# A change to a kernel

A Trainium2 kernel in Tile for eight cores. Each change is traced through the code before it is run; then its result is given, and at the end why.

## The inputs

From the reference program:

~~~python
D_MODEL = 1024
BATCH = 1
SEQ = 512
DEPTH = 2
CHUNK = 64
N_EVEN = (DEPTH + 1) // 2
N_ODD = DEPTH // 2
D_MIX = D_MODEL
D_A = D_MIX // 2
A_HEADS = 8
A_HEAD_DIM = D_A // A_HEADS
A_CONV = 4
LRU_C = 8.0
D_B = D_MIX // 2
B_GROUPS = 8
B_GROUP_DIM = D_B // B_GROUPS
SGU_BLOCK = 128
N_HEADS = 16
HEAD_DIM = D_MODEL // N_HEADS
N_PREV_CHUNKS = 8
BAND = (N_PREV_CHUNKS + 1) * CHUNK
MAX_REL = 256
N_REL = 2 * MAX_REL + 1
D_FF = 2752
FFN_CONV = 3
EPS = 1e-6
NEG_INF = -1e30
kernel_name = "hybrid_rglru_sgu_bandattn_convffn"
~~~

The reference program's inputs, by name, type and shape, before any split over the cores:

~~~text
x: bfloat16 [1, 512, 1024]
norm_ab: bfloat16 [1, 1024]
w_in_ab: bfloat16 [1, 1024, 2048]
lru_conv_w: bfloat16 [1, 4, 512]
lru_conv_b: bfloat16 [1, 512]
lru_gate_r_w: bfloat16 [1, 8, 64, 64]
lru_gate_r_b: bfloat16 [1, 512]
lru_gate_i_w: bfloat16 [1, 8, 64, 64]
lru_gate_i_b: bfloat16 [1, 512]
lru_lambda: bfloat16 [1, 512]
sgu_ln_g: bfloat16 [1, 512]
sgu_ln_b: bfloat16 [1, 512]
sgu_w: bfloat16 [1, 8, 128, 128]
sgu_b: bfloat16 [1, 8, 128]
w_out_ab: bfloat16 [1, 1024, 1024]
norm_attn: bfloat16 [1, 1024]
w_qkv: bfloat16 [1, 1024, 3072]
rel_bias: bfloat16 [1, 16, 513]
w_o: bfloat16 [1, 1024, 1024]
norm_ffn: bfloat16 [2, 1024]
ffn_w_up: bfloat16 [2, 1024, 5504]
ffn_conv_w: bfloat16 [2, 3, 5504]
ffn_conv_b: bfloat16 [2, 5504]
ffn_w_down: bfloat16 [2, 2752, 1024]
norm_final: bfloat16 [1024]
~~~

## The kernel

This version passes the check below. Parts that the changes do not touch are left out, as marked.

~~~python
from concourse import mybir
import concourse.bass as bass
from concourse.masks import make_identity
ALL8 = ("core_a", "core_b", "hbm")
GROUPS = [list(range(8))]
PIECES = [(0, 256), (256, 512)]
T = 512
KT = 8
FF = 344
FFT = [128, 128, 88]
PAD = 4
LRU_C = 8.0
EPS = 1e-6
BF = mybir.dt.bfloat16
F16 = mybir.dt.float16
F32 = mybir.dt.float32
F32R = mybir.dt.float32r
I32 = mybir.dt.int32
AF = mybir.ActivationFunctionType
ALU = mybir.AluOpType
AX = mybir.AxisListType
def input_shard_spec():
    return {
        "lru_conv_w": (None, None, ALL8),
        "lru_conv_b": (None, ALL8),
        "lru_gate_r_w": (None, ALL8, None, None),
        "lru_gate_r_b": (None, ALL8),
        "lru_gate_i_w": (None, ALL8, None, None),
        "lru_gate_i_b": (None, ALL8),
        "lru_lambda": (None, ALL8),
        "sgu_ln_g": (None, ALL8),
        "sgu_ln_b": (None, ALL8),
        "sgu_w": (None, ALL8, None, None),
        "sgu_b": (None, ALL8, None),
        "w_out_ab": (None, None, ALL8),
        "norm_attn": (None, ALL8),
        "rel_bias": (None, ALL8, None),
        "w_o": (None, None, ALL8),
        "norm_ffn": (None, ALL8),
        "ffn_w_down": (None, None, ALL8),
        "norm_final": (ALL8,),
    }
class K:
    def __init__(self, tc, ins, outs):
        self.tc = tc
        self.nc = tc.nc
        self.ins = {k: v[:] for k, v in ins.items()}
        self.out = outs[0]
    def rstd(self, out, ms):
        self.nc.gpsimd.tensor_tensor(out, ms, self.powc[:, 0:1].broadcast_to(list(ms.shape)), ALU.pow)
    def row_diag(self, j, rstd):
        nt = (PIECES[j][1] - PIECES[j][0]) // 128
        dg = self.work.tile([128, nt, 128], F32R, tag="dg", name="dg")
        for t in range(nt):
            self.nc.vector.tensor_scalar(dg[:, t, :], self.ident[:], rstd[:, t : t + 1], None, ALU.mult)
        return dg
    def row_bcast(self, rb, j, dg):
        nc = self.nc
        s, e = PIECES[j]
        n = e - s
        psb = self.ps.tile([128, n], F32, tag="misc", bufs=2, name="psb")
        for t in range(n // 128):
            nc.tensor.matmul(
                psb[:, t * 128 : (t + 1) * 128], lhsT=self.ones_r[:], rhs=dg[:, t, :], start=True, stop=True
            )
        nc.scalar.copy(rb[:, PAD + s : PAD + e], psb[:])
    def load(self):
        nc, ins = self.nc, self.ins
        W = self.wpool
        dma = nc.sync.dma_start
        x = ins["x"][0]
        self.xin = W.tile([128, 4, 1024], BF, name="xin")
        self.w_in = W.tile([128, KT, 256], BF, name="w_in")
        self.w_in16 = W.tile([128, KT, 256], F16, name="w_in16")
        self.w_out = W.tile([128, KT, 128], BF, name="w_out")
        self.w_o = W.tile([128, KT, 128], BF, name="w_o")
        self.w_qkv = W.tile([128, KT, 3, 128], BF, name="w_qkv")
        self.w_up = [W.tile([128, KT, 2, FF], BF, name=f"w_up{l}") for l in range(2)]
        self.w_dn = [W.tile([128, 3, KT, 128], BF, name=f"w_dn{l}") for l in range(2)]
        self.xs = W.tile([128, 4, 128], BF, name="xs")
        self.prA = W.tile([8, 128], BF, name="prA")
        self.prN = W.tile([8, 128], BF, name="prN")
        self.prB = W.tile([52, 128], BF, name="prB")
        self.gates = W.tile([65, 2, 64], BF, name="gates")
        self.sguw = W.tile([128, 128], BF, name="sguw")
        self.bsrow = W.tile([1, 128], BF, name="bsrow")
        self.lnb_b = W.tile([128, 64], BF, name="lnb_b")
        self.relraw = W.tile([2, 513], BF, name="relraw")
        self.reltab = W.tile([2, 640], BF, name="reltab")
        self.relr = W.tile([128, 2, 512], BF, name="relr")
        self.relw = W.tile([128, 2, 512], BF, name="relw")
        prA, prB = self.prA, self.prB
        adma = nc.scalar.dma_start
        nc.vector.memset(prA[:], 0.0)
        nc.vector.memset(prB[:], 0.0)
        for t in range(4):
            adma(out=self.xin[:, t, :], in_=x[t * 128 : (t + 1) * 128, :])
        dma(out=self.prN[:], in_=ins["norm_ab"][0].rearrange("(k p) -> k p", p=128))
        dma(out=prA[0:4, 0:64], in_=ins["lru_conv_w"][0])
        dma(out=prA[4:5, 0:64], in_=ins["lru_conv_b"])
        dma(out=prA[5:6, 0:64], in_=ins["lru_lambda"])
        dma(out=prA[6:7, 64:128], in_=ins["sgu_ln_g"])
        pid = nc.sync.partition_id()
        self.pid = pid
        wi = ins["w_in_ab"][0]
        for g, src in ((3, 3), (0, 0), (1, 2), (2, 1)):
            dma(
                out=self.w_in[:, :, g * 64 : (g + 1) * 64],
                in_=wi[:, bass.ds(pid * 64 + 512 * src, 64)].rearrange("(t p) c -> p t c", p=128),
            )
        g = nc.gpsimd.dma_start
        g(out=self.gates[0:64, 0, :], in_=ins["lru_gate_r_w"][0, 0])
        g(out=self.gates[0:64, 1, :], in_=ins["lru_gate_i_w"][0, 0])
        g(out=self.gates[64:65, 0, :], in_=ins["lru_gate_r_b"])
        g(out=self.gates[64:65, 1, :], in_=ins["lru_gate_i_b"])
        g(out=self.sguw[:], in_=ins["sgu_w"][0, 0])
        g(out=self.bsrow[:], in_=ins["sgu_b"][0])
        g(out=self.lnb_b[:], in_=ins["sgu_ln_b"].broadcast_to([128, 64]))
        dma(
            out=self.xs[:],
            in_=x[:, bass.ds(pid * 128, 128)].rearrange("(t p) c -> p t c", p=128),
        )
        dma(out=prB[48:49, :], in_=ins["norm_attn"])
        dma(out=prB[49:51, :], in_=ins["norm_ffn"])
        dma(out=prB[51:52, :], in_=ins["norm_final"].unsqueeze(0))
        wo = ins["w_out_ab"][0]
        dma(out=self.w_out[0:64, :, :], in_=wo[0:512, :].rearrange("(r p) c -> p r c", p=64))
        dma(out=self.w_out[64:128, :, :], in_=wo[512:1024, :].rearrange("(r p) c -> p r c", p=64))
        cw = ins["ffn_conv_w"].rearrange("l k (g c) -> (l k g) c", g=2)
        cb = ins["ffn_conv_b"].rearrange("l (g c) -> (l g) c", g=2)
        for t in range(3):
            off = pid * FF + t * 128
            dma(out=prB[t * 12 : t * 12 + 12, 0 : FFT[t]], in_=cw[:, bass.ds(off, FFT[t])])
            dma(out=prB[36 + t * 4 : 40 + t * 4, 0 : FFT[t]], in_=cb[:, bass.ds(off, FFT[t])])
        dma(out=self.relraw[:], in_=ins["rel_bias"][0])
        self.load_up(0)
    def load_rel(self):
        nc = self.nc
        nc.gpsimd.tensor_copy(self.reltab[:, 255:639], self.relraw[:, 512:128:-1])
        nc.gpsimd.tensor_copy(self.reltab[:, 0:255], self.relraw[:, 512:513].broadcast_to([2, 255]))
        scr = nc.dram_tensor("rel_scratch", [2, 640], BF)
        nc.sync.dma_start(out=scr[:, 0:639], in_=self.reltab[:, 0:639])
        for h in range(2):
            nc.sync.dma_start(out=self.relr[:, h, :], in_=bass.AP(scr, h * 640, [[1, 128], [1, 512]]))
        self.flip = self.wpool.tile([128, 128], BF, name="flip")
        nc.gpsimd.memset(self.flip[:], 0.0)
        nc.gpsimd.affine_select(
            out=self.flip[:], in_=self.flip[:], compare_op=ALU.not_equal, fill=1.0, base=-127,
            pattern=[[1, 128]], channel_multiplier=1,
        )
    def gated(self, after, **kw):
        d = self.nc.sync.dma_start(**kw)
        if after is not None:
            self.tc.add_manual_dep(
                d.ins, after.ins.name,
                mybir.DependencyInfo(mybir.DependencyClass.Sync, mybir.DependencyReason.DATA),
                reason="keep bulk loads behind the exchange",
            )
    def load_up(self, l, after=None):
        for g in range(2):
            self.gated(
                after,
                out=self.w_up[l][:, :, g, :],
                in_=self.ins["ffn_w_up"][l, :, bass.ds(self.pid * FF + 2752 * g, FF)].rearrange(
                    "(t p) c -> p t c", p=128
                ),
            )
    def load_dn(self, l, after=None):
        wd = self.ins["ffn_w_down"][l].rearrange("(r q) c -> q r c", q=FF)
        for t in range(3):
            self.gated(
                after, out=self.w_dn[l][0 : FFT[t], t, :, :], in_=wd[t * 128 : t * 128 + FFT[t], :, :]
            )
    def load_wo(self, after=None):
        ins = self.ins
        self.gated(after, out=self.w_o[:], in_=ins["w_o"][0].rearrange("(r p) c -> p r c", p=128))
    def load_attn(self, after=None):
        nc, ins = self.nc, self.ins
        for s in range(3):
            self.gated(
                after,
                out=self.w_qkv[:, :, s, :],
                in_=ins["w_qkv"][0, :, bass.ds(self.pid * 128 + 1024 * s, 128)].rearrange(
                    "(t p) c -> p t c", p=128
                ),
            )
    def prep(self):
        nc = self.nc
        W = self.wpool
        self.ident = W.tile([128, 128], BF, name="ident")
        make_identity(nc, self.ident[:])
        self.zw = W.tile([128, 512], BF, name="zw")
        nc.vector.memset(self.zw[:], 0.0)
    def warm(self, count):
        if count:
            ps = self.ps.tile([128, 512], F32, tag="acc", bufs=2, name="pswarm")
            for _ in range(count):
                self.nc.tensor.matmul(ps[:], lhsT=self.zw[:, 0:128], rhs=self.zw[:], start=True, stop=True)
    def prep_more(self):
        nc = self.nc
        W = self.wpool
        self.ident16 = W.tile([128, 128], F16, name="ident16")
        nc.vector.tensor_copy(self.ident16[:], self.ident[:])
        self.powc = W.tile([128, 1], F32, name="powc")
        nc.vector.memset(self.powc[:, 0:1], -0.5)
        self.tiny = W.tile([64, 1], F32, name="tiny")
        nc.vector.memset(self.tiny[:], 1e-30)
        self.ones = W.tile([128, 128], BF, name="ones")
        nc.vector.memset(self.ones[:], 1.0)
        self.mean1 = W.tile([128, 1], BF, name="mean1")
        nc.vector.memset(self.mean1[:], 1.0 / 1024)
        self.ones_r = W.tile([128, 128], F32R, name="ones_r")
        nc.vector.memset(self.ones_r[:].bitcast(F32), 1.0)
        self.xT = W.tile([128, KT, PAD + T], BF, name="xT")
        nc.vector.memset(self.xT[:, :, 0:PAD], 0.0)
        self.rb = [W.tile([128, PAD + T], F32, name=f"rb{i}") for i in range(2)]
        for b in self.rb:
            nc.vector.memset(b[:, 0:PAD], 0.0)
        self.ac = W.tile([65, T], F16, name="ac")
        nc.vector.memset(self.ac[64:65, :], 1.0)
        for st in range(2):
            nc.vector.memset(self.x_recv[st][0][:, :, 0:1], 0.0)
    def prep2(self):
        nc = self.nc
        W = self.wpool
        pst = self.ps.tile([128, 8], BF, tag="misc", bufs=2, name="pstn")
        nc.tensor.transpose(pst[:], self.prN[:], self.ident[0:8, 0:8])
        self.pn = W.tile([128, 8], F32, name="pn")
        nc.vector.tensor_copy(self.pn[:], pst[:])
    def fold(self, c0, c1):
        self.nc.vector.tensor_tensor(
            self.w_in16[:, :, c0:c1], self.w_in[:, :, c0:c1],
            self.pn[:].unsqueeze(2).broadcast_to([128, KT, c1 - c0]), ALU.mult,
        )
    def prep3(self):
        nc = self.nc
        W = self.wpool
        pst = self.ps.tile([128, 8], BF, tag="acc", bufs=2, name="pst")
        nc.tensor.transpose(pst[:], self.prA[:], self.ident[0:8, 0:8])
        self.pa = W.tile([128, 8], F32, name="pa")
        nc.vector.tensor_copy(self.pa[:], pst[:])
        pa = self.pa
        sp = W.tile([64, 8], F32, name="sp")
        lam = pa[0:64, 5:6]
        nc.vector.tensor_scalar(sp[:, 0:1], lam, -1.0, None, ALU.mult)
        nc.vector.tensor_tensor(sp[:, 3:4], lam, sp[:, 0:1], ALU.min)
        nc.vector.tensor_scalar(sp[:, 4:5], sp[:, 0:1], 0.0, None, ALU.max)
        nc.scalar.activation(sp[:, 1:2], sp[:, 3:4], AF.Exp)
        nc.scalar.activation(sp[:, 2:3], sp[:, 1:2], AF.Ln, bias=1.0)
        nc.scalar.preload_act_table_set("gelu_apprx_tanh_and_others")
        nc.vector.tensor_tensor(sp[:, 6:7], sp[:, 4:5], sp[:, 2:3], ALU.add)
        nc.vector.tensor_scalar(sp[:, 5:6], sp[:, 6:7], 0.25 * LRU_C, None, ALU.mult)
        nc.vector.tensor_scalar(sp[:, 7:8], sp[:, 6:7], -0.5 * LRU_C, None, ALU.mult)
        self.sp = sp
    def prep4(self):
        nc = self.nc
        W = self.wpool
        psw = self.ps.tile([128, 128], BF, tag="misc", bufs=2, name="psw")
        nc.tensor.transpose(psw[:], self.sguw[:], self.ident[:])
        self.swT = W.tile([128, 128], BF, name="swT")
        nc.vector.tensor_copy(self.swT[:], psw[:])
        nc.vector.memset(self.swT[64:128, 0:64], 0.0)
        psc = self.ps.tile([128, 128], F32, tag="misc", bufs=2, name="psc")
        nc.tensor.matmul(psc[64:128, :], lhsT=self.lnb_b[:], rhs=self.swT[:], start=True, stop=False)
        nc.tensor.matmul(
            psc[64:128, :], lhsT=self.ones[0:1, 0:64], rhs=self.bsrow[:], start=False, stop=True
        )
        self.sguC = W.tile([128, 128], F32, name="sguC")
        nc.vector.tensor_copy(self.sguC[64:128, :], psc[64:128, :])
    def prep_res(self):
        nc = self.nc
        self.xres = self.wpool.tile([128, T], F32, name="xres")
        psx = self.ps.tile([128, T], BF, tag="misc", bufs=2, name="psx")
        for t in range(4):
            nc.tensor.transpose(psx[:, t * 128 : (t + 1) * 128], self.xs[:, t, :], self.ident[:])
        nc.vector.tensor_copy(self.xres[:], psx[:])
        pst = self.ps.tile([128, 52], BF, tag="misc", bufs=2, name="pstb")
        nc.tensor.transpose(pst[:], self.prB[:], self.ident[0:52, 0:52])
        self.pc = self.wpool.tile([128, 52], F32, name="pc")
        nc.vector.tensor_copy(self.pc[:], pst[:])
        nc.vector.tensor_scalar(self.pc[:, 1:48:2], self.pc[:, 1:48:2], 0.5, None, ALU.mult)
    def prep_bias(self):
        nc = self.nc
        for h in range(2):
            psf = self.ps.tile([128, 512], F32, tag="up", bufs=4, name="psf")
            nc.tensor.matmul(psf[:], lhsT=self.flip[:], rhs=self.relr[:, h, :], start=True, stop=True)
            nc.scalar.activation(self.relw[:, h, :], psf[:], AF.Copy, scale=-1.0)
        nc.gpsimd.memset(self.relw[0:64, :, 448:512], 1e30)
    def first_sq(self, t, eng):
        nc = self.nc
        acc = self.ss0[:, t : t + 1]
        junk = self.work.tile([128, 1024], BF, tag="asb", name="junk")
        if eng == "a":
            nc.scalar.activation(junk[:], self.xin[:, t, :], AF.Square, scale=1.0 / 32, accum_out=acc)
        else:
            nc.vector.tensor_tensor_reduce(
                junk[:], self.xin[:, t, :], self.xin[:, t, :], 1.0 / 1024, 0.0, ALU.mult, ALU.add, acc
            )
    def first_rstd(self, j):
        t0, t1 = PIECES[j][0] // 128, PIECES[j][1] // 128
        ss = self.ss0[:, t0:t1]
        rstd = self.small.tile([128, t1 - t0], F32, tag="fn_r", name="rstd")
        self.nc.vector.tensor_scalar(ss, ss, EPS, None, ALU.add)
        self.rstd(rstd[:], ss)
        return rstd
    def first_T(self, j, tag, bufs):
        nc = self.nc
        s, e = PIECES[j]
        n = e - s
        t0, nt = s // 128, n // 128
        kpb = 1024 // n
        out = []
        for k0 in range(0, KT, kpb):
            pst = self.ps.tile([128, kpb, n], BF, tag=tag, bufs=bufs, name="pstx")
            for t in range(nt):
                for k in range(kpb):
                    nc.tensor.transpose(
                        pst[:, k, t * 128 : (t + 1) * 128],
                        self.xin[:, t0 + t, (k0 + k) * 128 : (k0 + k + 1) * 128],
                        self.ident[:],
                    )
            out.append((self.xT[:, k0 : k0 + kpb, PAD + s : PAD + e], pst))
        return out
    def mixer_mm(self, j, part):
        nc = self.nc
        s, e = PIECES[j]
        n = e - s
        nt = n // 128
        xT = self.xT
        if part == "v":
            ps = self.ps.tile([128, nt, 64], F32, tag="acc", bufs=2, name="psv")
            for t in range(nt):
                for k in range(KT):
                    nc.tensor.matmul(
                        ps[:, t, :],
                        lhsT=xT[:, k, PAD + s + t * 128 : PAD + s + (t + 1) * 128],
                        rhs=self.w_in16[:, k, 192:256],
                        start=k == 0,
                        stop=k == KT - 1,
                    )
        else:
            c0, c1, halo = (0, 128, 3) if part == "z" else (128, 192, 0)
            ps = self.ps.tile([128, n + halo], F32, tag="up", bufs=4, name="psz")
            for k in range(KT):
                nc.tensor.matmul(
                    ps[0 : c1 - c0, :], lhsT=self.w_in16[:, k, c0:c1], rhs=xT[:, k, PAD + s - halo : PAD + e],
                    start=k == 0, stop=k == KT - 1,
                )
        self.mx[j]["ps" + part] = ps
    def mixer_v(self, j, rstd):
        nc = self.nc
        s, e = PIECES[j]
        n = e - s
        nt = n // 128
        st = self.mx[j]
        W = self.work
        gv = W.tile([128, nt, 64], F32, tag="gv", name="gv")
        for t in range(nt):
            nc.scalar.activation(gv[:, t, :], st["psv"][:, t, :], AF.Gelu_apprx_tanh, scale=rstd[:, t : t + 1])
        lnst = self.keep.tile([128, nt, 6], F32, name=f"lnst{j}")
        for t in range(nt):
            nc.vector.bn_stats(lnst[:, t, :], gv[:, t, :])
        trig = self.bcast(self.ln_recv[j][:], lnst[:].rearrange("p t f -> p (t f)"))
        st["gv"] = gv
        return trig
    def mixer_conv(self, j):
        nc = self.nc
        s, e = PIECES[j]
        n = e - s
        st = self.mx[j]
        W = self.work
        rb, pa = self.rb[1], self.pa
        z = W.tile([128, n + 3], F32, tag="mz", name="mz")
        nc.vector.tensor_tensor(z[:], st["psz"][:], rb[:, PAD + s - 3 : PAD + e], ALU.mult)
        c = W.tile([64, n], F32, tag="cva", bufs=1, name="cva")
        nc.vector.tensor_scalar(c[:], z[0:64, 3 : 3 + n], pa[0:64, 3:4], pa[0:64, 4:5], ALU.mult, ALU.add)
        c2 = W.tile([64, n], F32, tag="cvb", bufs=1, name="cvb")
        nc.vector.scalar_tensor_tensor(c2[:], z[0:64, 2 : 2 + n], pa[0:64, 2:3], c[:], ALU.mult, ALU.add)
        c3 = W.tile([64, n], F32, tag="cvc", bufs=1, name="cvc")
        nc.vector.scalar_tensor_tensor(c3[:], z[0:64, 1 : 1 + n], pa[0:64, 1:2], c2[:], ALU.mult, ALU.add)
        ac = self.ac
        nc.vector.scalar_tensor_tensor(ac[0:64, s:e], z[0:64, 0:n], pa[0:64, 0:1], c3[:], ALU.mult, ALU.add)
        st["z"] = z
    def mixer_psr(self, j):
        s, e = PIECES[j]
        psr = self.ps.tile([64, 2, e - s], F32, tag="misc", bufs=2, name="psr")
        for g in range(2):
            self.nc.tensor.matmul(
                psr[:, g, :], lhsT=self.gates[:, g, :], rhs=self.ac[:, s:e], start=True, stop=True
            )
        self.mx[j]["psr"] = psr
    def mixer_gelu(self, j):
        nc = self.nc
        s, e = PIECES[j]
        n = e - s
        st = self.mx[j]
        W = self.work
        z = st["z"]
        zg = W.tile([64, n], F32, tag="mzg", name="mzg")
        nc.vector.tensor_tensor(zg[:], st["psg"][0:64, :], self.rb[1][0:64, PAD + s : PAD + e], ALU.mult)
        ga = W.tile([64, n], F32, tag="ga", name="ga")
        gu = W.tile([128, n], F32, tag="gu", name="gu")
        nc.scalar.activation(gu[64:128, :], z[64:128, 3 : 3 + n], AF.Gelu_apprx_tanh)
        nc.scalar.activation(ga[:], zg[:], AF.Gelu_apprx_tanh)
        st.update(ga=ga, gu=gu)
    def mixer_gates(self, j):
        nc = self.nc
        s, e = PIECES[j]
        n = e - s
        st = self.mx[j]
        W = self.work
        sp = self.sp
        psr = st["psr"]
        th = W.tile([64, 2, n], F32, tag="th", bufs=1, name="th")
        nc.scalar.activation(th[:], psr[:], AF.Tanh, scale=0.5)
        tt = W.tile([64, n], F32, tag="tt", bufs=1, name="tt")
        nc.scalar.activation(tt[:], th[:, 0, :], AF.Tanh, bias=sp[:, 5:6], scale=sp[:, 5:6])
        nc.scalar.preload_act_table_set("natural_log_exp_and_others")
        lg = W.tile([64, n], F32, tag="llg", bufs=1, name="llg")
        nc.scalar.activation(lg[:], tt[:], AF.Ln, bias=self.tiny[:], scale=0.25)
        a = W.tile([64, n], F32, tag="la", bufs=1, name="la")
        nc.scalar.activation(a[:], th[:, 0, :], AF.Exp, bias=sp[:, 7:8], scale=sp[:, 7:8])
        sq = W.tile([64, n], F32, tag="lsq", bufs=1, name="lsq")
        nc.scalar.activation(sq[:], lg[:], AF.Exp, scale=0.5)
        if j < len(PIECES) - 1:
            nc.scalar.preload_act_table_set("gelu_apprx_tanh_and_others")
        else:
            nc.scalar.preload_act_table_set("exp_and_others")
        st.update(th=th, a=a, sq=sq)
    def mixer_ix(self, j):
        nc = self.nc
        s, e = PIECES[j]
        n = e - s
        st = self.mx[j]
        W = self.work
        th = st["th"]
        ix = W.tile([64, n], F32, tag="lix", bufs=1, name="lix")
        nc.vector.scalar_tensor_tensor(ix[:], th[:, 1, :], 1.0, self.ac[0:64, s:e], ALU.add, ALU.mult)
        st["ix"] = ix
    def mixer_scan(self, j):
        nc = self.nc
        s, e = PIECES[j]
        n = e - s
        st = self.mx[j]
        W = self.work
        a, sq, ix = st["a"], st["sq"], st["ix"]
        ia = W.tile([64, n], F32, tag="lia", bufs=1, name="lia")
        nc.vector.scalar_tensor_tensor(ia[:], a[:], 1.0, ix[:], ALU.add, ALU.mult)
        u = W.tile([64, n], F32, tag="lu", bufs=1, name="lu")
        nc.vector.tensor_tensor(u[:], ia[:], sq[:], ALU.mult)
        self.mixer_vn(j)
        h = self.hs
        init = 0.0 if s == 0 else h[:, s - 1 : s]
        nc.vector.tensor_tensor_scan(h[:, s:e], a[:], u[:], init, ALU.mult, ALU.add)
        y = self.ypay[j]
        nc.vector.tensor_tensor(y[0:64, :], h[:, s:e], st["ga"][:], ALU.mult)
    def mixer_sgu(self, j):
        nc = self.nc
        s, e = PIECES[j]
        n = e - s
        nt = n // 128
        W = self.work
        st = self.mx[j]
        mv = self.small.tile([128, nt, 2], F32, tag="mv", name="mv")
        rv = self.ln_recv[j][:].rearrange("p r (t f) -> p r t f", f=6)
        for t in range(nt):
            self.arrived = nc.vector.bn_aggr(mv[:, t, :], rv[:, :, t, :])
        rstd = self.small.tile([128, nt], F32, tag="lnr", name="lnr")
        nc.vector.tensor_scalar(rstd[:], mv[:, :, 1], EPS, None, ALU.add)
        self.rstd(rstd[:], rstd[:])
        st["ln"] = mv, rstd
    def mixer_vn(self, j):
        nc = self.nc
        s, e = PIECES[j]
        nt = (e - s) // 128
        st = self.mx[j]
        mv, rstd = st["ln"]
        vn = self.work.tile([128, nt, 64], F16, tag="vn", name="vn")
        for t in range(nt):
            nc.vector.tensor_scalar(
                vn[:, t, :], st["gv"][:, t, :], mv[:, t, 0:1], rstd[:, t : t + 1], ALU.subtract, ALU.mult
            )
        st["vn"] = vn
    def mixer_sgu_out(self, j):
        nc = self.nc
        s, e = PIECES[j]
        n = e - s
        nt = n // 128
        W = self.work
        st = self.mx[j]
        vn = st["vn"]
        psm = self.ps.tile([128, n], F32, tag="misc", bufs=2, name="psm")
        for t in range(nt):
            nc.tensor.matmul(
                psm[64:128, t * 128 : (t + 1) * 128], lhsT=vn[:, t, :], rhs=self.swT[:], start=True, stop=True
            )
        y = self.ypay[j]
        m = W.tile([128, n], F32, tag="sgm", name="sgm")
        nc.vector.scalar_tensor_tensor(
            m[64:128, :].rearrange("p (t i) -> p t i", i=128),
            psm[64:128, :].rearrange("p (t i) -> p t i", i=128),
            self.pa[64:128, 6:7],
            self.sguC[64:128, :].unsqueeze(1).broadcast_to([64, nt, 128]),
            ALU.mult,
            ALU.add,
        )
        nc.vector.tensor_tensor(y[64:128, :], m[64:128, :], st["gu"][64:128, :], ALU.mult)
        self.bcast(self.y_recv[j][:], y)
    def sem(self):
        self.nsem += 1
        return self.cc.sems[self.nsem - 1]
    def bcast(self, recv, src):
        sem = self.sem()
        self.cc.remote_dma_broadcast_einops(
            recv, src[:], remote_sem=sem, repeat="R p f -> S p R f"
        )
        trig = self.nc.cur_bb.bb.instructions[-1]
        self.cc.wait_inc(sem, 16, acquire=[recv])
        return trig
    def proj_out(self, j, recv, w):
        nc = self.nc
        s, e = PIECES[j]
        ps = self.ps.tile([128, e - s], F32, tag="acc", bufs=2, name="pso")
        for r in range(8):
            nc.tensor.matmul(ps[:], lhsT=w[:, r, :], rhs=recv[:, r, :], start=r == 0, stop=r == 7)
        return ps
    def resid(self, j, ps, stage, gcol):
        nc = self.nc
        s, e = PIECES[j]
        n = e - s
        xr = self.xres[:, s:e]
        nc.vector.tensor_tensor(xr, xr, ps[:], ALU.add)
        g = self.pc[:, gcol : gcol + 1]
        sq = self.work.tile([128, n], BF, tag="sq", name="sq")
        nc.scalar.activation(sq[:], xr, AF.Square)
        pay = self.xpay[stage][j]
        if stage < 3:
            nc.vector.tensor_scalar(pay[:, 0 : n // 2].bitcast(BF), xr, g, None, ALU.mult)
            return sq, None
        xg = self.work.tile([128, n], BF, tag="xgf", name="xgf")
        nc.vector.tensor_scalar(xg[:], xr, g, None, ALU.mult)
        return sq, xg
    def send_x(self, j, stage, sqxg):
        nc = self.nc
        sq, xg = sqxg
        s, e = PIECES[j]
        n = e - s
        nt = n // 128
        pay = self.xpay[stage][j]
        pss = self.ps.tile([128, nt], F32, tag="misc", bufs=2, name="pss")
        for t in range(nt):
            nc.tensor.matmul(
                pss[:, t : t + 1], lhsT=sq[:, t * 128 : (t + 1) * 128], rhs=self.mean1[:],
                start=True, stop=True,
            )
        if xg is not None:
            pst = self.ps.tile([128, n], BF, tag="misc", bufs=2, name="pstf")
            for t in range(nt):
                nc.tensor.transpose(
                    pst[:, t * 128 : (t + 1) * 128], xg[:, t * 128 : (t + 1) * 128], self.ident[:]
                )
            nc.scalar.copy(pay[:, 0 : n // 2].bitcast(BF), pst[:])
        nc.vector.tensor_scalar(pay[:, n // 2 : n // 2 + nt], pss[:], EPS / 8, None, ALU.add)
        return self.bcast(self.x_recv[stage][j][:, :, 1:], pay)
    def norm_stats(self, j, stage):
# ... lines 566 to 570 left out
        ss = self.small.tile([128, nt], F32, tag="nss", name="nss")
# ... lines 572 to 574 left out
        rstd = self.small.tile([128, nt], F32, tag="nrs", name="nrs")
        self.rstd(rstd[:], ss[:])
        return rstd
    def norm_in(self, j, stage):
        recv = self.x_recv[stage][j]
        rstd = self.norm_stats(j, stage)
        if j > 0 and stage != 1:
            m = (PIECES[j - 1][1] - PIECES[j - 1][0]) // 2
            self.nc.vector.tensor_copy(recv[:, :, 0:1], self.x_recv[stage][j - 1][:, :, m : m + 1])
        return rstd
    def ffn_up(self, l, stage, pending, bulk=None):
        nc = self.nc
        rb = self.rb[stage % 2]
        W = self.work
        items = [(j, t, g) for j in range(len(PIECES)) for t in range(3) for g in range(2)]
        st = {}
        trig = {}
        def col(t, g, i):
            m = FFT[t]
            c = t * 12 + (3 * l + i) * 2 + g if i < 3 else 36 + t * 4 + 2 * l + g
            return self.pc[0:m, c : c + 1]
        def mm(i):
# ... lines 597 to 599 left out
            ps = self.ps.tile([128, n + 2], F32, tag="up", bufs=4, name="psup")
# ... lines 601 to 609 left out
        def scale(i):
# ... lines 611 to 615 left out
            z = W.tile([128, n + 2], F16, tag="fz", bufs=4, name="fz")
            nc.vector.tensor_tensor(z[0:m, :], ps[0:m, :], rb[0:m, PAD + s - 2 : PAD + e], ALU.mult)
            a = W.tile([128, n], F16, tag="fa", name="fa")
            nc.scalar.activation(
                a[0:m, :], z[0:m, 2 : 2 + n], AF.Identity, bias=col(t, g, 3), scale=col(t, g, 2)
            )
            b = W.tile([128, n], F16, tag="fb", bufs=4, name="fb")
            nc.scalar.activation(b[0:m, :], z[0:m, 1 : 1 + n], AF.Copy, scale=col(t, g, 1))
            st["z", i] = (z, a, b, n)
        def tap(i):
            _, t, g = items[i]
            m = FFT[t]
            z, a, b, n = st["z", i]
            c0 = W.tile([128, n], F16, tag="fc0", bufs=3, name="fc0")
            nc.vector.scalar_tensor_tensor(
                c0[0:m, :], z[0:m, 0:n], col(t, g, 0), a[0:m, :], ALU.mult, ALU.add
            )
            st["c0", i] = c0
        def add(i):
# ... lines 635 to 638 left out
            c = W.tile([128, n], F16, tag=f"fd{g}", bufs=3, name="fd")
# ... lines 640 to 642 left out
            if g == 0:
                th = W.tile([128, n], F32, tag="fth", name="fth")
                nc.scalar.activation(th[0:m, :], c[0:m, :], AF.Tanh, scale=0.5)
                st["th", i] = th
        def gate(i):
            _, t, g = items[i]
            m = FFT[t]
            th, gt = st.pop(("th", i)), st.pop(("c", i))
            sg = W.tile([128, 256], F16, tag="fsg", name="fsg")
            nc.vector.scalar_tensor_tensor(sg[0:m, :], th[0:m, :], 1.0, gt[0:m, :], ALU.add, ALU.mult)
            st["sg", i] = sg
        def hidden(i):
            j, t, g = items[i]
            m = FFT[t]
            sg, ut = st.pop(("sg", i)), st.pop(("c", i + 1))
            h = self.hpay[l][j][t]
            eng = nc.gpsimd if i < len(items) - 2 else nc.vector
            eng.tensor_tensor(h[:], sg[0:m, :], ut[0:m, :], ALU.mult)
            trig[j, t] = self.bcast(self.h_recv[l][j][t][:], h)
        n = len(items)
        r0 = self.norm_in(0, stage)
        r1 = dg = None
        for i in range(n + 2):
            if i < n:
                if i == 6:
                    self.row_bcast(rb, 1, dg)
                if i == 0:
                    pending[0]()
                mm(i)
                if i == 0:
                    self.row_bcast(rb, 0, self.row_diag(0, r0))
                if i == 1:
                    pending[1]()
                scale(i)
                if i == 0:
                    continue
            late = i >= n
            if i - 1 < n:
                tap(i - 1)
            if not late and i % 2 == 1 and i >= 3:
                gate(i - 3)
            if i - 1 < n:
                add(i - 1)
            if not late and i % 2 == 1 and i >= 3:
                hidden(i - 3)
            if late and i == n + 1:
                gate(n - 2)
                hidden(n - 2)
            if i == 2:
                r1 = self.norm_in(1, stage)
                if bulk is not None:
                    bulk(self.arrived)
            if i == 3:
                dg = self.row_diag(1, r1)
        return trig
    def ffn_down(self, j, l, mid=None):
        nc = self.nc
        s, e = PIECES[j]
        n = e - s
        ps = self.ps.tile([128, n], F32, tag="acc", bufs=2, name="psd")
        for t in range(3):
            m = FFT[t]
            recv = self.h_recv[l][j][t]
            for r in range(8):
                nc.tensor.matmul(
                    ps[:], lhsT=self.w_dn[l][0:m, t, r, :], rhs=recv[:, r, :],
                    start=(t == 0 and r == 0), stop=(t == 2 and r == 7),
                )
            if t == 0 and mid is not None:
                mid()
        return ps
    def qk_mm(self, j, stage, mid=None):
        nc = self.nc
        n = PIECES[j][1] - PIECES[j][0]
        xg = self.x_recv[stage][j]
        pq = []
        for i in range(2):
            ps = self.ps.tile([128, n], F32, tag="acc", bufs=2, name="psqk")
            for k in range(KT):
                nc.tensor.matmul(
                    ps[:], lhsT=self.w_qkv[:, k, i, :], rhs=xg[:, k, 1 : 1 + n // 2].bitcast(BF),
                    start=k == 0, stop=k == KT - 1,
                )
            pq.append(ps)
            if i == 0 and mid is not None:
                mid()
        return pq
    def qk_scale(self, j, stage, pq):
        nc = self.nc
        s, e = PIECES[j]
        rb = self.rb[stage % 2][:, PAD + s : PAD + e]
        nc.vector.scalar_tensor_tensor(self.qT[:, s:e], pq[0][:], -0.125, rb, ALU.mult, ALU.mult)
        nc.vector.tensor_tensor(self.kT[:, s:e], pq[1][:], rb, ALU.mult)
    def v_mm(self, j, stage, rstd):
        nc = self.nc
        s, e = PIECES[j]
        xg = self.x_recv[stage][j]
        for t in range(s // 128, e // 128):
            ps = self.ps.tile([128, 128], F32, tag="up", bufs=4, name="psv2")
            tt = t - s // 128
            for k in range(KT):
                nc.tensor.matmul(
                    ps[:], lhsT=xg[:, k, 1 + tt * 64 : 1 + (tt + 1) * 64].bitcast(BF), rhs=self.w_qkv[:, k, 2, :],
                    start=k == 0, stop=k == KT - 1,
                )
            nc.scalar.activation(self.vt[:, t, :], ps[:], AF.Copy, scale=rstd[:, tt : tt + 1])
    def attn_scores(self, qt):
        nc = self.nc
        W = self.work
        w = (qt + 1) * 128
        mx = self.small.tile([128, 6], F32, tag="amx", bufs=4, name="amx")
        p = W.tile([128, 2, w], F16, tag=f"ap{qt}", bufs=1, name="ap")
        for h in range(2):
            hp = slice(h * 64, (h + 1) * 64)
            pss = self.ps.tile([128, w], F32, tag="up", bufs=4, name="pssc")
            nc.tensor.matmul(
                pss[:], lhsT=self.qT[hp, qt * 128 : (qt + 1) * 128], rhs=self.kT[hp, 0:w],
                start=True, stop=True,
            )
            sb = W.tile([128, 512], F32, tag="asb", name="asb")
            nc.vector.tensor_tensor_reduce(
                sb[:, 0:w], pss[:], self.relw[:, h, 512 - w : 512], 1.0, 3.0e38, ALU.add, ALU.min,
                mx[:, h : h + 1],
            )
            nc.scalar.activation(
                p[:, h, :], sb[:, 0:w], AF.Exp, bias=mx[:, h : h + 1], scale=-1.0,
                accum_out=mx[:, 2 + h : 3 + h],
            )
        return p, mx
    def attn_norm(self, pm):
        p, mx = pm
        self.nc.vector.reciprocal(mx[:, 4:6], mx[:, 2:4])
        for h in range(2):
            self.nc.vector.tensor_scalar(p[:, h, :], p[:, h, :], mx[:, 4 + h : 5 + h], None, ALU.mult)
    def attn_T(self, qt, pm):
        nc = self.nc
        p, _ = pm
        w = (qt + 1) * 128
        out = []
        for h in range(2):
            pst = self.ps.tile([128, w], F16, tag="misc", bufs=2, name="pstp")
            for b in range(qt + 1):
                nc.tensor.transpose(
                    pst[:, b * 128 : (b + 1) * 128], p[:, h, b * 128 : (b + 1) * 128], self.ident16[:]
                )
            pt = self.work.tile([128, 512], F16, tag="apt", bufs=4, name="apt")
            if h == 0:
                nc.scalar.copy(pt[:, 0:w], pst[:])
            else:
                nc.vector.tensor_copy(pt[:, 0:w], pst[:])
            out.append(pt)
        return out
    def attn_pv(self, qt, pts):
        nc = self.nc
        pso = self.ps.tile([128, 128], F32, tag="acc", bufs=2, name="psov")
        for h in range(2):
            hp = slice(h * 64, (h + 1) * 64)
            for b in range(qt + 1):
                nc.tensor.matmul(
                    pso[hp, :], lhsT=self.vt[:, b, hp], rhs=pts[h][:, b * 128 : (b + 1) * 128],
                    start=b == 0, stop=b == qt,
                )
        j = next(j for j, (s, e) in enumerate(PIECES) if s <= qt * 128 < e)
        s, e = PIECES[j]
        nc.vector.tensor_copy(self.opay[j][:, qt * 128 - s : (qt + 1) * 128 - s], pso[:])
        if (qt + 1) * 128 == e:
            self.bcast(self.o_recv[j][:], self.opay[j])
    def final(self, j):
        nc = self.nc
        s, e = PIECES[j]
        n = e - s
        nt = n // 128
        recv = self.x_recv[3][j]
        rstd = self.norm_stats(j, 3)
        for t in range(nt):
            fo = self.work.tile([128, 8, 128], BF, tag="asb", name="fo")
            nc.vector.tensor_scalar(
                fo[:], recv[:, :, 1 + t * 64 : 1 + (t + 1) * 64].bitcast(BF), rstd[:, t : t + 1], None, ALU.mult
# ... lines 821 to 824 left out
    def build(self):
        tc, nc = self.tc, self.nc
        NP = len(PIECES)
# ... lines 828 to 835 left out
        ):
            kp = self.keep
            ln = [e - s for s, e in PIECES]
            self.ln_recv = [kp.tile([128, 8, ln[j] // 128 * 6], F32, name=f"lnr{j}") for j in range(NP)]
            self.ypay = [kp.tile([128, ln[j]], F16, name=f"yp{j}") for j in range(NP)]
            self.y_recv = [kp.tile([128, 8, ln[j]], F16, name=f"yr{j}") for j in range(NP)]
            xw = [n // 2 + n // 128 for n in ln]
            self.xpay = [[kp.tile([128, xw[j]], F32, name=f"xp{st}_{j}") for j in range(NP)] for st in range(4)]
            xr = [[kp.tile([128, 8, 1 + xw[j]], F32, name=f"xr{st}_{j}") for j in range(NP)] for st in range(2)]
            self.x_recv = [xr[0], xr[1], xr[0], xr[1]]
            self.hpay = [[[kp.tile([FFT[t], ln[j]], F16, name=f"hp{l}_{j}_{t}") for t in range(3)] for j in range(NP)] for l in range(2)]
            hr = [[kp.tile([FFT[t], 8, ln[j]], F16, name=f"hr{j}_{t}") for t in range(3)] for j in range(NP)]
            self.h_recv = [hr, hr]
            self.opay = [kp.tile([128, ln[j]], F16, name=f"op{j}") for j in range(NP)]
            self.o_recv = self.y_recv
            self.qT = kp.tile([128, T], F16, name="qT")
            self.kT = kp.tile([128, T], F16, name="kT")
            self.vt = kp.tile([128, 4, 128], F16, name="vt")
            self.hs = kp.tile([64, T], F32, name="hs")
            shared = [*self.ln_recv, *self.y_recv]
            shared = [t[:] for t in shared]
            for st in range(2):
                shared += [t[:, :, 1:] for t in self.x_recv[st]]
            for j in range(NP):
                shared += [t[:] for t in hr[j]]
            nsem = (1 + 1 + 4 + 6 + 1) * NP
            with tc.collective(replica_groups=GROUPS, shared_outs=shared, sems=nsem) as self.cc:
                E = mybir.EngineType
                with tc.manual_schedule(engines={E.PE, E.Activation, E.DVE, E.Pool}):
                    self.body()
    def body(self):
        nc = self.nc
        self.ss0 = self.wpool.tile([128, 4], F32, name="ss0")
        nc.scalar.preload_act_table_set("natural_log_exp_and_others")
        self.prep()
        self.load()
        self.prep_more()
        self.warm(6)
        self.prep2()
        TA = self.first_T(0, "misc", 2)
        self.first_sq(0, "a")
        self.first_sq(1, "v")
        r0 = self.first_rstd(0)
        nc.vector.tensor_copy(*[v[:] for v in TA[0]])
        nc.vector.tensor_copy(*[v[:] for v in TA[1]])
        self.fold(192, 256)
        self.first_sq(2, "a")
        self.first_sq(3, "a")
        TB = self.first_T(1, "up", 4)
        nc.scalar.copy(*[v[:] for v in TB[0]])
        nc.vector.tensor_copy(*[v[:] for v in TB[1]])
        self.prep3()
        dg0 = self.row_diag(0, r0)
        self.mixer_mm(0, "v")
        self.row_bcast(self.rb[1], 0, dg0)
        self.fold(0, 64)
        self.fold(64, 128)
        self.mixer_v(0, r0)
        r1 = self.first_rstd(1)
        self.load_rel()
        self.fold(128, 192)
        self.mixer_mm(0, "z")
        self.mixer_conv(0)
        self.mixer_mm(0, "g")
        self.mixer_gelu(0)
        self.mixer_mm(1, "v")
        self.row_bcast(self.rb[1], 1, self.row_diag(1, r1))
        self.mixer_v(1, r1)
        self.mixer_mm(1, "z")
        self.mixer_psr(0)
        self.mixer_conv(1)
        self.mixer_gates(0)
        self.mixer_mm(1, "g")
        self.mixer_ix(0)
        self.mixer_gelu(1)
        self.mixer_psr(1)
        self.prep4()
        self.mixer_sgu(0)
        self.mixer_scan(0)
        self.mixer_sgu_out(0)
        self.mixer_gates(1)
        self.mixer_sgu(1)
        self.load_dn(0, self.arrived)
        self.mixer_ix(1)
        self.mixer_scan(1)
        self.mixer_sgu_out(1)
        self.prep_res()
        ps = self.proj_out(0, self.y_recv[0], self.w_out)
        self.send_x(0, 0, self.resid(0, ps, 0, 49))
        self.prep_bias()
        sx = self.ffn(0, 0, 48, self.late_proj(self.y_recv[1], self.w_out, 0, 49), self.load_attn)
        self.attn_all(sx)
        sx = self.ffn(1, 2, 51, self.late_proj(self.o_recv[1], self.w_o, 2, 50), lambda a: self.load_dn(1, a))
        sx()
        for j in range(2):
            self.final(j)
    def late_proj(self, recv, w, stage, gcol):
        box = []
        def project():
            ps = self.proj_out(1, recv, w)
            box.append(self.resid(1, ps, stage, gcol))
        return project, lambda: self.send_x(1, stage, box[0])
    def attn_all(self, send_prev):
        rb = self.rb[1]
        dg0 = self.row_diag(0, self.nr0)
        pq = self.qk_mm(0, 1, send_prev)
        self.row_bcast(rb, 0, dg0)
        self.qk_scale(0, 1, pq)
        self.v_mm(0, 1, self.nr0)
        r1 = self.norm_in(1, 1)
        self.load_wo(self.arrived)
        self.load_up(1, self.arrived)
        p0 = self.attn_scores(0)
        dg1 = self.row_diag(1, r1)
        p1 = self.attn_scores(1)
        self.attn_norm(p0)
        pq = self.qk_mm(1, 1)
        self.row_bcast(rb, 1, dg1)
        t0 = self.attn_T(0, p0)
        self.attn_norm(p1)
        t1 = self.attn_T(1, p1)
        self.v_mm(1, 1, r1)
        self.qk_scale(1, 1, pq)
        self.attn_pv(0, t0)
        p2 = self.attn_scores(2)
        self.attn_pv(1, t1)
        p3 = self.attn_scores(3)
        self.attn_norm(p2)
        t2 = self.attn_T(2, p2)
        self.attn_norm(p3)
        self.attn_pv(2, t2)
        t3 = self.attn_T(3, p3)
        ps = self.proj_out(0, self.o_recv[0], self.w_o)
        sx = self.resid(0, ps, 2, 50)
        self.attn_pv(3, t3)
        self.send_x(0, 2, sx)
    def ffn(self, l, stage, gcol, pending, bulk=None):
        self.ffn_up(l, stage, pending, bulk)
        ps0 = self.ffn_down(0, l)
        sx = self.resid(0, ps0, stage + 1, gcol)
        ps1 = self.ffn_down(1, l, lambda: self.send_x(0, stage + 1, sx))
        if stage + 1 < 3:
            self.nr0 = self.norm_in(0, stage + 1)
        sx1 = self.resid(1, ps1, stage + 1, gcol)
        return lambda: self.send_x(1, stage + 1, sx1)
def kernel(tc, ins, outs):
    K(tc, ins, outs).build()
~~~

## The check

Each version is built for the chip and then run in the instruction-level simulator with its race detector on. The run must end, and the outputs must be finite and agree with the reference within bounds. A version can fail by a data race, a semaphore race, a deadlock, NaN or inf, wrong values, a read of memory that it has not written, or a refusal by the build. The simulator fills memory that was never written with NaN and refuses most reads of bytes that still belong to an earlier tile. Tile gives a tile its slot at its first write; tiles of one tag take their slots in the order in which the code first writes them, while other ready work may be reordered; a deadlock over slots is found when the kernel is built. The race detector takes semaphore waits and drains, with what follows from them, as order. Queue order serves between TensorE's matmuls and transposes, except in the row-tile case below; on another engine it does not order a compute instruction's write after an earlier compute instruction's read, whatever the distance. It also counts as data races, when nothing orders them, two engines on one PSUM bank and 32-partition quadrant, reads included; two matmuls from different row tiles of one tiling mode into one bank and quadrant; and two Pool instructions in which different Q7 cores both read or both write the same 16 partitions, the cores being counted from each operand's start partition. A wait on an engine's compute instruction covers its earlier compute instructions. Most reads of SBUF or PSUM bytes last written under another tensor's name are refused, padding included.

## Change 1, to the kernel above

~~~diff
--- before.py
+++ after.py
@@ -54,11 +54,11 @@
         for t in range(nt):
             self.nc.vector.tensor_scalar(dg[:, t, :], self.ident[:], rstd[:, t : t + 1], None, ALU.mult)
         return dg
-    def row_bcast(self, rb, j, dg):
-        nc = self.nc
-        s, e = PIECES[j]
-        n = e - s
-        psb = self.ps.tile([128, n], F32, tag="misc", bufs=2, name="psb")
+    def row_bcast(self, rb, j, dg, tag="misc", bufs=2):
+        nc = self.nc
+        s, e = PIECES[j]
+        n = e - s
+        psb = self.ps.tile([128, n], F32, tag=tag, bufs=bufs, name="psb")
         for t in range(n // 128):
             nc.tensor.matmul(
                 psb[:, t * 128 : (t + 1) * 128], lhsT=self.ones_r[:], rhs=dg[:, t, :], start=True, stop=True
@@ -93,13 +93,9 @@
         adma = nc.scalar.dma_start
         nc.vector.memset(prA[:], 0.0)
         nc.vector.memset(prB[:], 0.0)
-        for t in range(4):
+        for t in range(2):
             adma(out=self.xin[:, t, :], in_=x[t * 128 : (t + 1) * 128, :])
         dma(out=self.prN[:], in_=ins["norm_ab"][0].rearrange("(k p) -> k p", p=128))
-        dma(out=prA[0:4, 0:64], in_=ins["lru_conv_w"][0])
-        dma(out=prA[4:5, 0:64], in_=ins["lru_conv_b"])
-        dma(out=prA[5:6, 0:64], in_=ins["lru_lambda"])
-        dma(out=prA[6:7, 64:128], in_=ins["sgu_ln_g"])
         pid = nc.sync.partition_id()
         self.pid = pid
         wi = ins["w_in_ab"][0]
@@ -108,6 +104,12 @@
                 out=self.w_in[:, :, g * 64 : (g + 1) * 64],
                 in_=wi[:, bass.ds(pid * 64 + 512 * src, 64)].rearrange("(t p) c -> p t c", p=128),
             )
+        adma(out=prA[0:4, 0:64], in_=ins["lru_conv_w"][0])
+        adma(out=prA[4:5, 0:64], in_=ins["lru_conv_b"])
+        adma(out=prA[5:6, 0:64], in_=ins["lru_lambda"])
+        adma(out=prA[6:7, 64:128], in_=ins["sgu_ln_g"])
+        for t in range(2, 4):
+            dma(out=self.xin[:, t, :], in_=x[t * 128 : (t + 1) * 128, :])
         g = nc.gpsimd.dma_start
         g(out=self.gates[0:64, 0, :], in_=ins["lru_gate_r_w"][0, 0])
         g(out=self.gates[0:64, 1, :], in_=ins["lru_gate_i_w"][0, 0])
@@ -248,10 +250,12 @@
         nc.scalar.activation(sp[:, 1:2], sp[:, 3:4], AF.Exp)
         nc.scalar.activation(sp[:, 2:3], sp[:, 1:2], AF.Ln, bias=1.0)
         nc.scalar.preload_act_table_set("gelu_apprx_tanh_and_others")
+        self.sp = sp
+    def prep3_tail(self):
+        nc, sp = self.nc, self.sp
         nc.vector.tensor_tensor(sp[:, 6:7], sp[:, 4:5], sp[:, 2:3], ALU.add)
         nc.vector.tensor_scalar(sp[:, 5:6], sp[:, 6:7], 0.25 * LRU_C, None, ALU.mult)
         nc.vector.tensor_scalar(sp[:, 7:8], sp[:, 6:7], -0.5 * LRU_C, None, ALU.mult)
-        self.sp = sp
     def prep4(self):
         nc = self.nc
         W = self.wpool
@@ -270,11 +274,11 @@
     def prep_res(self):
         nc = self.nc
         self.xres = self.wpool.tile([128, T], F32, name="xres")
-        psx = self.ps.tile([128, T], BF, tag="misc", bufs=2, name="psx")
+        psx = self.ps.tile([128, T], BF, tag="acc", bufs=2, name="psx")
         for t in range(4):
             nc.tensor.transpose(psx[:, t * 128 : (t + 1) * 128], self.xs[:, t, :], self.ident[:])
         nc.vector.tensor_copy(self.xres[:], psx[:])
-        pst = self.ps.tile([128, 52], BF, tag="misc", bufs=2, name="pstb")
+        pst = self.ps.tile([128, 52], BF, tag="acc", bufs=2, name="pstb")
         nc.tensor.transpose(pst[:], self.prB[:], self.ident[0:52, 0:52])
         self.pc = self.wpool.tile([128, 52], F32, name="pc")
         nc.vector.tensor_copy(self.pc[:], pst[:])
@@ -774,8 +778,10 @@
         self.nc.vector.reciprocal(mx[:, 4:6], mx[:, 2:4])
         for h in range(2):
             self.nc.vector.tensor_scalar(p[:, h, :], p[:, h, :], mx[:, 4 + h : 5 + h], None, ALU.mult)
-    def attn_T(self, qt, pm):
-        nc = self.nc
+    def attn_T(self, qt, pm, mid=None):
+        nc = self.nc
+        if mid is not None:
+            mid()
         p, _ = pm
         w = (qt + 1) * 128
         out = []
@@ -881,28 +887,29 @@
         self.fold(192, 256)
         self.first_sq(2, "a")
         self.first_sq(3, "a")
-        TB = self.first_T(1, "up", 4)
-        nc.scalar.copy(*[v[:] for v in TB[0]])
-        nc.vector.tensor_copy(*[v[:] for v in TB[1]])
-        self.prep3()
         dg0 = self.row_diag(0, r0)
         self.mixer_mm(0, "v")
         self.row_bcast(self.rb[1], 0, dg0)
         self.fold(0, 64)
         self.fold(64, 128)
+        self.prep3()
         self.mixer_v(0, r0)
+        self.mixer_mm(0, "z")
+        self.fold(128, 192)
+        TB = self.first_T(1, "up", 4)
+        self.mixer_conv(0)
+        self.prep3_tail()
+        nc.scalar.copy(*[v[:] for v in TB[0]])
+        nc.vector.tensor_copy(*[v[:] for v in TB[1]])
         r1 = self.first_rstd(1)
-        self.load_rel()
-        self.fold(128, 192)
-        self.mixer_mm(0, "z")
-        self.mixer_conv(0)
         self.mixer_mm(0, "g")
         self.mixer_gelu(0)
+        self.mixer_psr(0)
+        self.load_rel()
         self.mixer_mm(1, "v")
         self.row_bcast(self.rb[1], 1, self.row_diag(1, r1))
         self.mixer_v(1, r1)
         self.mixer_mm(1, "z")
-        self.mixer_psr(0)
         self.mixer_conv(1)
         self.mixer_gates(0)
         self.mixer_mm(1, "g")
@@ -913,13 +920,13 @@
         self.mixer_sgu(0)
         self.mixer_scan(0)
         self.mixer_sgu_out(0)
+        self.prep_res()
         self.mixer_gates(1)
         self.mixer_sgu(1)
         self.load_dn(0, self.arrived)
         self.mixer_ix(1)
         self.mixer_scan(1)
         self.mixer_sgu_out(1)
-        self.prep_res()
         ps = self.proj_out(0, self.y_recv[0], self.w_out)
         self.send_x(0, 0, self.resid(0, ps, 0, 49))
         self.prep_bias()
@@ -938,8 +945,10 @@
     def attn_all(self, send_prev):
         rb = self.rb[1]
         dg0 = self.row_diag(0, self.nr0)
-        pq = self.qk_mm(0, 1, send_prev)
-        self.row_bcast(rb, 0, dg0)
+        def mid():
+            self.row_bcast(rb, 0, dg0)
+            send_prev()
+        pq = self.qk_mm(0, 1, mid)
         self.qk_scale(0, 1, pq)
         self.v_mm(0, 1, self.nr0)
         r1 = self.norm_in(1, 1)
@@ -950,25 +959,24 @@
         p1 = self.attn_scores(1)
         self.attn_norm(p0)
         pq = self.qk_mm(1, 1)
-        self.row_bcast(rb, 1, dg1)
-        t0 = self.attn_T(0, p0)
-        self.attn_norm(p1)
+        self.row_bcast(rb, 1, dg1, "up", 4)
+        t0 = self.attn_T(0, p0, lambda: self.attn_norm(p1))
         t1 = self.attn_T(1, p1)
+        self.attn_pv(0, t0)
+        self.attn_pv(1, t1)
+        self.qk_scale(1, 1, pq)
         self.v_mm(1, 1, r1)
-        self.qk_scale(1, 1, pq)
-        self.attn_pv(0, t0)
         p2 = self.attn_scores(2)
-        self.attn_pv(1, t1)
         p3 = self.attn_scores(3)
+        ps = self.proj_out(0, self.o_recv[0], self.w_o)
         self.attn_norm(p2)
+        sx = self.resid(0, ps, 2, 50)
         t2 = self.attn_T(2, p2)
         self.attn_norm(p3)
+        self.send_x(0, 2, sx)
         self.attn_pv(2, t2)
         t3 = self.attn_T(3, p3)
-        ps = self.proj_out(0, self.o_recv[0], self.w_o)
-        sx = self.resid(0, ps, 2, 50)
         self.attn_pv(3, t3)
-        self.send_x(0, 2, sx)
     def ffn(self, l, stage, gcol, pending, bulk=None):
         self.ffn_up(l, stage, pending, bulk)
         ps0 = self.ffn_down(0, l)
~~~

### Trace

**1. The diff, hunk by hunk.**
- `row_bcast` gains `tag` and `bufs`; the defaults stay "misc" and 2.
- `load`: xin tiles 0 and 1 stay on the Activation queue and tiles 2 and 3 go to the sync queue. The four prA loads move from sync to Activation.
- `prep3` is split. The DVE ops that write sp columns 5, 6 and 7 become `prep3_tail`.
- `prep_res`: psx and pstb go from tag misc to tag acc.
- `attn_T` gains a `mid` callback, called first.
- `body`: first_T(1), prep3, fold(128,192), first_rstd(1), load_rel, mixer_psr(0) and prep_res are reordered.
- `attn_all`, head: row_bcast(0) and send_prev run between the two matmul groups of qk_mm(0).
- `attn_all`, rest: psb of piece 1 takes tag up, and qk_scale(1), v_mm(1), both early attn_pv calls, proj_out(0), resid and send_x are reordered.

**2. `load`.** Does a prA DMA overtake `nc.vector.memset(prA[:], 0.0)`? Both access prA, and Tile records that write-after-write and generates the semaphore, whichever queue issues the DMA. prA rows 0–3, 4, 5 and 6 are disjoint, and `prep3` reads them through a tracked transpose. For xin[:, 2:4], the readers first_sq(2), first_sq(3) and first_T(1) come after the DMAs in the code. The question is answered by the tile dependencies.

**3. `prep3_tail`.** Who reads sp columns 5 and 7? Only `mixer_gates`, through `bias=sp[:, 5:6]` and `bias=sp[:, 7:8]`. The body calls prep3, mixer_v(0), mixer_mm(0,"z"), fold(128,192), first_T(1), mixer_conv(0), prep3_tail, and only later mixer_gates(0). The inputs of the tail are sp[:, 4:5] and sp[:, 2:3], both written in prep3. `self.sp = sp` is set before the tail runs. Every byte is written first.

**4. Mixer operands.** mixer_mm(0,"z") now precedes fold(128,192). It reads `self.w_in16[:, k, c0:c1]` with c0, c1 = 0, 128, which fold(0,64) and fold(64,128) have filled. Columns 128–191 are read by mixer_mm(0,"g"), which follows fold(128,192). mixer_conv(0) reads `pa`, written in prep3, and rb[1] from row_bcast(0). mixer_mm(1,"v") reads xT of piece 1, written by the two TB copies. mixer_psr(0) reads ac[:, 0:256], written by mixer_conv(0). These are all in order.

**5. PSUM tags in the body.**
- acc, 2 slots, first writes in order: pswarm, psv(0), prep3's pst, psv(1), psx, pstb. pst takes the slot pswarm left; psv(1) needs one slot back, and pst is released by the DVE copy inside prep3, psv(0) by the Gelu in mixer_v(0). Both readers precede it.
- psx and pstb need psv(1) and its predecessor gone; mixer_v(1) lies well before prep_res.
- up, 4 slots: psz(0), two TB tiles (kpb = 1024 // 256 = 4, so KT = 8 gives 2), psg(0). The next, psz(1), waits for mixer_conv(0), which has been issued.
- misc, 2 slots: psr(0) is live until mixer_gates(0). psb(1) takes the other slot and is released by its ScalarE copy, before mixer_gates(0) in that queue. psr(1) comes after both. psw, psc and psm(0) then pass one by one through the slot beside psr(1), each with its own reader issued before the next.

No cycle appears here.

**6. `attn_all`, head.** `mid` is called after pq[0]'s eight matmuls. row_bcast(0) takes a misc slot, send_prev takes pss in misc, and pq[1] takes the second acc slot. psb is read by `nc.scalar.copy`, pss by a DVE `tensor_scalar`; neither waits for pq. qk_scale(0) then reads both pq tiles and frees both acc slots. send_prev still precedes norm_in(1,1), whose data it sends. The head holds.

**7. `attn_all`, after the second qk_mm.** Can the acc tag, with 2 slots, serve the new order? `qk_mm` runs `for i in range(2)` with `ps = self.ps.tile([128, n], F32, tag="acc", bufs=2, name="psqk")`:
- i = 0: pq[0] takes one acc slot, eight matmuls.
- i = 1: pq[1] takes the other, eight matmuls.

After `pq = self.qk_mm(1, 1)` both slots are full. The only readers of these two tiles are in `qk_scale`: `pq[0][:], -0.125, rb` and `pq[1][:], rb`, both on DVE. The releases depend on those readers.

The new order is then row_bcast(1) in up, attn_T(0) and attn_T(1) in misc (none needs acc), then `self.attn_pv(0, t0)`, `self.attn_pv(1, t1)`, and only then `self.qk_scale(1, 1, pq)`. attn_pv(0) creates `pso = self.ps.tile([128, 128], F32, tag="acc", bufs=2, name="psov")`. Its first matmul (h = 0, b = 0) is the third acc tile while two are live.

**8. Can DVE free a slot early?** The DVE order, as printed, is attn_norm(p1), copies of attn_T(0) and attn_T(1), then attn_pv(0)'s `nc.vector.tensor_copy(self.opay[j][...], pso[:])`, attn_pv(1)'s copy, then qk_scale's two ops. `tc.manual_schedule(engines={E.PE, E.Activation, E.DVE, E.Pool})` encloses the body and names both engines, so code order stands on DVE and PE. The chain is:
- the PE matmul into psov(0) waits for a pq slot;
- the pq slot waits for qk_scale on DVE;
- qk_scale stands behind the DVE copy of psov(0);
- that copy waits for the PE matmul into psov(0).

This is a closed cycle. The earlier code called qk_scale(1) before attn_pv(0), so the pq readers stood ahead of that copy; the diff removes that order. Could the tag have spare slots? The three tags total 2 + 2 + 4 = 8 banks, the full count of PSUM banks per partition that the Trainium skill gives, and acc names `bufs=2` at every use.

**9. Remaining places.** `row_bcast(rb, 1, dg1, "up", 4)` reuses a slot whose pssc reader precedes it. attn_T's `mid` normalises p1 before attn_T(1) transposes it. amx has 4 bufs for p0 to p3, and apt has 4 for t0 and t1. proj_out(0) follows attn_pv(1), whose `(qt + 1) * 128 == e` (256) sends opay[0], so its input is sent first. resid and send_x(0,2) use pso in acc and pss in misc with readers issued before later demand. No second fault shows. The omitted parts of add, build, ffn_up, final, norm_stats, prep_more and scale do not touch this order.

**10. Weighing.** The cycle of steps 7 and 8 needs no timing: three acc tiles, two slots, and the only release behind a copy that needs the third. It should be met when slots are allotted at build, before any simulated instruction. Data hazards elsewhere closed. The forecast is a deadlock over the acc slots in `attn_all`.

Verdict before the run: it deadlocks (chance of passing: 3 in 100).

### Result

The version deadlocked.

~~~text
concourse.bass_interp.DeadlockException: Deadlock detected!
Tile psov_1118 (needed by I-1119, InstMatmult from kernel.py::807) is waiting for a slot of tag 'acc' of pool 'ps' (bufs=2); all of that tag's slots are held by psqk_1075, psqk_1084.
If the tiles on a line above must be live at the same time, raise bufs= for their tag or give some of them another tag.
Core 0, ins I-1120, InstMatmult from kernel.py::807 deadlocked waiting for instruction I-1119, InstMatmult from kernel.py::807 to start in instruction I-1120
Core 0, ins I-1121, InstTensorCopy from kernel.py::813 deadlocked waiting for instruction I-1120, InstMatmult from kernel.py::807 to complete in instruction I-1121
Core 0, ins I-1121, InstTensorCopy from kernel.py::813 deadlocked waiting for instruction I-1119, InstMatmult from kernel.py::807 to complete in instruction I-1121
Core 0, ins I-1123, InstMatmult from kernel.py::807 deadlocked waiting for instruction I-1119, InstMatmult from kernel.py::807 to start in instruction I-1123
Core 0, ins I-1126, InstMatmult from kernel.py::807 deadlocked waiting for instruction I-1119, InstMatmult from /opt
~~~

## Trying a fix

Steps 7 and 8 found this fault: psov_1118 wants an acc slot (bufs=2), psqk_1075 and psqk_1084 hold both, and I-1121 is the DVE copy ahead of their readers. The message is cut at its end. The repair must put qk_scale(1) before attn_pv(0).

~~~diff
--- before.py
+++ after.py
@@ -963,7 +963,7 @@
         t0 = self.attn_T(0, p0, lambda: self.attn_norm(p1))
         t1 = self.attn_T(1, p1)
+        self.qk_scale(1, 1, pq)
         self.attn_pv(0, t0)
         self.attn_pv(1, t1)
-        self.qk_scale(1, 1, pq)
         self.v_mm(1, 1, r1)
         p2 = self.attn_scores(2)
~~~

Both psqk readers now precede the psov copies on DVE; they need only finished matmuls and the ScalarE copy into rb, issued before attn_T. The acc tiles that follow, psov(0), psov(1), pso, psov(2) and psov(3), each find an earlier reader already issued. The risk is a fault hidden by the build's stop: a remote buffer rewritten too early, or a left-out buffer count. The printed orders show none, so passing is likely. Chance of passing: 88 in 100.

The patched version passed the check.

The run confirms that the order of the calls alone was the fault: `qk_scale` now precedes both `psov` copies on DVE, and no second fault appeared. The patched version was not run on a chip. The patch cures the fault for the check. It gives up one part of the change, `qk_scale(1)` behind the two early `attn_pv` calls. By the printed order, the place directly after `self.row_bcast(rb, 1, dg1, "up", 4)` would also open the cycle; that place was not run. The word "must" before the patch is too strong: the message also names another tag for some of the tiles as a way out.

## Why change 1 failed

A slot of a tag returns only after the readers of its tile. `tc.manual_schedule` fixes DVE to code order, so a reader that stands behind work waiting for that slot can never free it. The messages show who holds the slots; this rule is not printed there. In the kernel before the change, `self.qk_scale(1, 1, pq)` stood before `self.attn_pv(0, t0)`, and that order protected these lines.

On a chip. The build stops while the instructions are being ordered, so no program exists and nothing reaches a chip.

The trace in hindsight. Steps 7 and 8 decided it, and they hold.

Two details elsewhere are off. Step 4 credits all of `ac[:, 0:256]` to mixer_conv(0), which writes rows 0 to 63 only; row 64 comes from the memset in `prep_more`. Step 9 lists `prep_more` among the omitted parts, although it is printed without a gap.

The sentence in step 9 that the omitted parts "do not touch this order" rested on left-out lines. The failing run does not test the closures of steps 2 to 4, since it stops while ordering. The patched version, which moves one call, passed the check and so supports them. The trace named no second fault, and none showed.

To carry over. When calls are reordered under a manual schedule, count the live tiles of each PSUM tag at every new allocation. Then check that the reader which must release a slot does not stand, in its engine's order, behind work that needs the tile waiting for that slot.
